# A change to a kernel

A Trainium2 kernel in Tile for eight cores. Each change is traced through the code before it is run; then its result is given, and at the end why.

## The inputs

From the reference program:

~~~python
D_MODEL = 1024
BATCH = 1
SEQ = 512
DEPTH = 2
CHUNK = 64
N_A_LAYERS = DEPTH // 2
N_B_LAYERS = DEPTH - N_A_LAYERS
EPS = 1e-6
MA_HEADS = 8
MA_QK = 64
MA_V = D_MODEL // MA_HEADS
MA_CONV = 4
MA_QK_COLS = 2 * MA_HEADS * MA_QK
MA_PROJ = MA_QK_COLS + 2 * D_MODEL + 2 * MA_HEADS
SB_HEADS = 16
SB_DIM = D_MODEL // SB_HEADS
SB_BLOCK = 128
PEER_HEADS = 8
PEER_NKEYS = 128
PEER_EXPERTS = PEER_NKEYS * PEER_NKEYS
PEER_QDIM = 256
PEER_TOPK = 16
PEER_BLOCK = 128
kernel_name = 'hybrid_mlstm_stickbreaking_peer'
_drawn_inputs = setup_float32
def setup_float32(seed: int = 0) -> dict:
    key = jax.random.key(0)
    ks = jax.random.split(key, 24)
    f32 = jnp.float32
    d = D_MODEL
    def nrm(k, shape, scale):
        return jax.random.normal(k, shape, f32) * scale
    def gain(k, shape):
        return 1.0 + 0.02 * jax.random.normal(k, shape, f32)
    if_base = jnp.concatenate([jnp.zeros((MA_HEADS,), f32), jnp.linspace(3.0, 6.0, MA_HEADS, dtype=f32)])
    return {
        'x': nrm(ks[0], (BATCH, SEQ, d), 1.0),
        'c': nrm(ks[1], (BATCH, d), 1.0),
        'ada_w': nrm(ks[2], (DEPTH, d, 6 * d), 0.5 * d ** -0.5),
        'ada_b': nrm(ks[3], (DEPTH, 6 * d), 0.01),
        'norm_mix_g': gain(ks[4], (DEPTH, d)),
        'norm_ffn_g': gain(ks[5], (DEPTH, d)),
        'ma_w_in': nrm(ks[6], (N_A_LAYERS, d, MA_PROJ), d ** -0.5),
        'ma_conv_w': nrm(ks[7], (N_A_LAYERS, MA_CONV, MA_QK_COLS), MA_CONV ** -0.5),
        'ma_b_if': if_base + nrm(ks[8], (N_A_LAYERS, 2 * MA_HEADS), 0.1),
        'ma_hnorm_g': gain(ks[9], (N_A_LAYERS, MA_HEADS, MA_V)),
        'ma_w_out': nrm(ks[10], (N_A_LAYERS, d, d), d ** -0.5),
        'kv_ada_w': nrm(ks[11], (d, 2 * d), 0.5 * d ** -0.5),
        'kv_ada_b': nrm(ks[12], (2 * d,), 0.01),
        'kv_norm_g': gain(ks[13], (d,)),
        'kv_w': nrm(ks[14], (d, 2 * d), d ** -0.5),
        'k_norm_g': gain(ks[15], (SB_DIM,)),
        'sb_w_q': nrm(ks[16], (N_B_LAYERS, d, d), d ** -0.5),
        'sb_q_norm_g': gain(ks[17], (N_B_LAYERS, SB_DIM)),
        'sb_w_out': nrm(ks[18], (N_B_LAYERS, d, d), d ** -0.5),
        'peer_w_q': nrm(ks[19], (DEPTH, d, PEER_HEADS * PEER_QDIM), d ** -0.5),
        'peer_sub_keys': nrm(ks[20], (DEPTH, 2, PEER_NKEYS, PEER_QDIM // 2), (PEER_QDIM // 2) ** -0.5),
        'peer_u': nrm(ks[21], (DEPTH, PEER_EXPERTS, d), d ** -0.5),
        'peer_v': nrm(ks[22], (DEPTH, PEER_EXPERTS, d), PEER_HEADS ** -0.5),
    }
def setup_float32(seed=0):
    import zlib
    import numpy as np
    out = dict(_drawn_inputs(seed))
    spreads = {}
    factors = {'ada_b': 3.67,
     'norm_mix_g': 7.136,
     'norm_ffn_g': 4.581,
     'ma_hnorm_g': 8.0,
     'kv_ada_b': 8.0,
     'kv_norm_g': 8.0,
     'k_norm_g': 8.0,
     'sb_q_norm_g': 8.0}
    for name, (base, spread) in spreads.items():
        noise = np.random.default_rng([zlib.crc32(name.encode()), seed]).standard_normal(out[name].shape)
        drawn = base * np.exp(spread * noise) if base else spread * noise
        out[name] = __import__('jax').numpy.asarray(drawn.astype(out[name].dtype))
    for name, factor in factors.items():
        out[name] = (out[name] * factor).astype(out[name].dtype)
    return out
def setup_inputs():
    return {k: jnp.asarray(v).astype(jnp.bfloat16) for k, v in setup_float32(0).items()}
~~~

## The kernel

This version passes the check below. Parts that the changes do not touch are left out, as marked.

~~~python
from concourse import mybir, bass
from concourse.kernels.custom_comms.mesh import (
    tile_mesh_allgather_device,
    tile_mesh_alltoall_device,
    tile_mesh_reducescatter_device,
)
DEBUG = False
RG = [list(range(8))]
BF = mybir.dt.bfloat16
F16 = mybir.dt.float16
F32 = mybir.dt.float32
I32 = mybir.dt.int32
ALU = mybir.AluOpType
ACT = mybir.ActivationFunctionType
AX = mybir.AxisListType
EPS = 1e-6
LNEXP = "natural_log_exp_and_others"
GELU = "gelu_and_others"
E8 = ("core_a", "core_b", "hbm")
def input_shard_spec():
    return {
        "ada_w": (None, None, E8),
        "ada_b": (None, E8),
        "kv_ada_w": (None, E8),
        "kv_ada_b": (E8,),
        "ma_hnorm_g": (None, E8, None),
        "sb_w_q": (None, None, E8),
        "peer_u": (None, E8, None),
        "peer_v": (None, E8, None),
    }
def kernel(tc, ins, outs):
    nc = tc.nc
    pid = nc.partition_id()
    V, S, T, P = nc.vector, nc.scalar, nc.tensor, nc.gpsimd
    ld = nc.sync.dma_start
    def dbg(name, ap):
        if DEBUG:
            d = nc.dram_tensor("dbg_" + name, list(ap.shape), ap.dtype)
            nc.sync.dma_start(out=d[tuple(slice(None) for _ in ap.shape)], in_=ap)
    from contextlib import ExitStack
    DI = mybir.DependencyInfo
    NOSYNC = DI(mybir.DependencyClass.NoSync, mybir.DependencyReason.DATA)
    SYNC = DI(mybir.DependencyClass.Sync, mybir.DependencyReason.DATA)
    tabs = {"pre": None, "cur": []}
    def use_set(name):
        p = S.preload_act_table_set(name)
        for i in tabs["cur"]:
            tc.add_manual_dep(p.ins, i.ins.name, NOSYNC, reason="table set order")
        if tabs["pre"] is not None:
            tc.add_manual_dep(p.ins, tabs["pre"].ins.name, NOSYNC, reason="table set order")
        tabs["pre"], tabs["cur"] = p, []
    def tact(*a, **k):
        i = S.activation(*a, **k)
        tc.add_manual_dep(i.ins, tabs["pre"].ins.name, NOSYNC, reason="table set order")
        tabs["cur"].append(i)
        return i
    def behind(i, j):
        tc.add_manual_dep(i.ins, j.ins.name, NOSYNC, reason="issue order")
        return i
    last, nxt = {}, {}
    chain = []
    def bulk(out, in_):
        i = ld(out=out, in_=in_)
        if len(chain) < 3:
            tc.add_manual_dep(i.ins, last["gs"].ins.name, SYNC, reason="prefetch after the all-gather")
        else:
            tc.add_manual_dep(i.ins, chain[-3].ins.name, SYNC, reason="prefetch depth")
        chain.append(i)
        return i
    with ExitStack() as top:
        const = top.enter_context(tc.sbuf_pool(name="const", bufs=1))
        big = top.enter_context(tc.sbuf_pool(name="big", bufs=1))
        bv = top.enter_context(tc.sbuf_pool(name="bv", bufs=1))
        res = top.enter_context(tc.sbuf_pool(name="res", bufs=1))
        ps = top.enter_context(tc.psum_pool(name="ps", bufs=2))
        ps4 = top.enter_context(tc.psum_pool(name="ps4", bufs=4))
        def bank(name, tag, dt=F32, shape=(128, 512)):
            return (ps4 if tag == "mm" else ps).tile(list(shape), dt, name=name, tag=tag)
        stc = const.tile([8, 128], BF, name="stc")
        ld(out=stc[:], in_=ins["c"][0].rearrange("(k p) -> k p", p=128))
        st = const.tile([128, 128], BF, name="st")
        V.memset(st[:], 0.0)
        ld(out=st[0:12, :], in_=ins["ada_b"][:, :].rearrange("l (b p) -> (l b) p", p=128))
        aw = big.tile([128, 8, 1024], BF, name="aw", tag="wq0")
# ... lines 85 to 87 left out
        idf = const.tile([128, 128], F32, name="idf")
        P.memset(idf[:], 0.0)
        P.affine_select(out=idf[:], in_=idf[:], compare_op=ALU.not_equal, fill=1.0, base=0, pattern=[[-1, 128]], channel_multiplier=1)
        idb = const.tile([128, 128], BF, name="idb")
        V.tensor_copy(out=idb[:], in_=idf[:])
        idh = const.tile([128, 128], F16, name="idh")
        V.tensor_copy(out=idh[:], in_=idf[:])
# ... lines 95 to 98 left out
        bif = const.tile([1, 16], BF, name="bif")
        ldp(out=bif[:], in_=ins["ma_b_if"][:, :])
        warm = const.tile([128, 512], BF, name="warm")
        V.memset(warm[:], 0.5)
        def warm_up(n, after=None):
            for _ in range(n):
                pw = bank("pw", "u")
                m = T.matmul(pw[:], lhsT=warm[:, 0:128], rhs=warm[:], start=True, stop=True)
                if after is not None:
                    behind(m, after)
        warm_up(4)
        pair = const.tile([128, 128], F32, name="pair")
        onesf = const.tile([128, 128], F32, name="onesf")
        V.memset(onesf[:], 1.0)
        one_row = onesf[0:1, :]
        one16 = const.tile([1, 512], F16, name="one16")
        V.memset(one16[:], 1.0)
        epsc = const.tile([128, 1], F32, name="epsc")
        V.memset(epsc[:], EPS)
        cols = const.tile([128, 128], F32, name="cols")
        cols2 = const.tile([128, 128], F32, name="cols2")
        adaG = [const.tile([128, 8, 6], F32, name="adaG0"), const.tile([128, 48], F32, name="adaG1")]
        adaK = const.tile([128, 16], F32, name="adaK")
        cs2 = const.tile([128, 8, 2], F16, name="cs2")
        a1k = const.tile([128, 8], F32, name="a1k")
        adaG1 = const.tile([128, 8, 8], F32, name="adaGx")
        kTs = const.tile([128, 2, 2, 128], BF, name="kTs")
        wout = big.tile([128, 8, 1024], BF, name="wout", tag="wout")
        uT = big.tile([128, 8, 2048], BF, name="uT", tag="uT")
        w1 = big.tile([128, 8, 384], BF, name="w1")
        wq1, wkv = w1[:, :, 0:128], w1[:, :, 128:384]
        ws1 = w1[:].bitcast(F16)
        x_own = res.tile([128, 512], F32, name="x_own")
        def u_load(L, t, es):
            for e in es:
                bulk(out=t[:, e, :], in_=ins["peer_u"][L][e * 128 : (e + 1) * 128, :])
        def src(un, e):
            return un[e // 8][:, e % 8] if isinstance(un, list) else un[:, e]
        def u_transpose(un, uT, es, after=None, eng=lambda e: V if e % 2 else S, cafter=None, vafter=None):
            for e in es:
                pt = bank("ptu", "u", BF, (128, 8, 128))
                for k in range(8):
                    t = T.transpose(pt[:, k, :], src(un, e)[:, k * 128 : (k + 1) * 128], idb[:])
                    if after is not None:
                        behind(t, after)
                last["ut"] = t
                if eng(e) is V:
                    i = V.tensor_copy(out=uT[:, :, e * 128 : (e + 1) * 128], in_=pt[:])
                    if vafter is not None:
                        behind(i, vafter)
                else:
                    i = S.copy(out=uT[:, :, e * 128 : (e + 1) * 128], in_=pt[:])
                    if cafter is not None:
                        behind(i, cafter)
        def ada_cols(wt, nb, bias, name, after=None):
            pa = bank("pa" + name, "u", F32, (128, nb, 2))
            for b in range(nb):
                for k in range(8):
                    m = T.matmul(pa[:, b, :], lhsT=wt[:, k, b * 128 : (b + 1) * 128], rhs=cs2[:, k, :], start=k == 0, stop=k == 7)
                    if after is not None:
                        behind(m, after)
            o = const.tile([128, nb], F32, name="ada_o" + name)
            V.tensor_add(out=o[:], in0=pa[:, :, 0], in1=bias[:, 0:nb])
            last["ada"] = V.tensor_add(out=o[:], in0=o[:], in1=pa[:, :, 1])
            last["pa"] = m
            return o
        def rstd_of(pool, ssq, n, name):
            r = pool.tile(list(ssq.shape), F32, name=name)
            np_ = ssq.shape[0]
            tact(r[:], ssq, ACT.Ln, bias=epsc[0:np_, :], scale=1.0 / n)
            tact(r[:], r[:], ACT.Exp, scale=-0.5)
            return r
        def bcast_row(pool, vec, name, tag, opool=None):
            vb = pool.tile([128, 4, 2, 64], F32, name="vb" + name, tag="X2")
            V.tensor_copy(out=vb[:], in_=vec.rearrange("p (n k) -> p k n", n=2).unsqueeze(3).to_broadcast([128, 4, 2, 64]))
            pr = bank("pr" + name, "u")
            for k in range(4):
                T.matmul(pr[:, k * 128 : (k + 1) * 128], lhsT=vb[:, k].rearrange("p n t -> p (n t)"), rhs=idf[:], start=True, stop=True)
            o = (opool or pool).tile([128, 512], F32, name="row" + name, tag=tag)
            S.copy(out=o[:], in_=pr[:])
            return o
        def fill_behind(n, i):
            for _ in range(n):
                pw = bank("pw", "t")
                last["fill"] = behind(T.matmul(pw[:], lhsT=warm[:, 0:128], rhs=warm[:], start=True, stop=True), i)
        def own_norm_T(pool, name, fill=0, mid=None):
            junk = pool.tile([128, 512], F32, name="junk" + name, tag="X0")
            ssq = pool.tile([128, 1], F32, name="ssq" + name, tag="ssq")
            last["sq"] = S.activation(junk[:], x_own[:], ACT.Square, accum_out=ssq[:])
            pss = bank("pss" + name, "u", F32, (128, 1))
            pm = T.matmul(pss[:], lhsT=pair[:], rhs=ssq[:], start=True, stop=True)
            if mid:
                mid(pm)
            if fill:
                fill_behind(fill, last["ut"] if mid else pm)
            r = pool.tile([128, 1], F32, name="rs" + name)
            V.tensor_scalar(r[:], pss[:], 1.0 / 1024.0, EPS, ALU.mult, ALU.add)
            P.tensor_tensor(r[:], r[:], nhalf[:], ALU.pow)
            xn = pool.tile([128, 512], F32, name="xn" + name, tag="X1")
            V.tensor_scalar(xn[:], x_own[:], r[:], None, ALU.mult)
            pts = [bank("pT" + name, "mm", F32, (128, 2, 2, 64)) for _ in range(2)]
            for k in range(4):
                last["pT"] = T.transpose(pts[k // 2][:, k % 2].rearrange("p n t -> p (n t)"), xn[:, k * 128 : (k + 1) * 128], idf[:])
                if fill:
                    behind(last["pT"], last["fill"])
            return pts
        def out_proj_residual(pool, yA, w, g, name, after=None):
            py = bank("py" + name, "mm")
            for k in range(8):
                for n in range(2):
                    last["py"] = T.matmul(py[64 * n : 64 * n + 64, :], lhsT=yA[:, k, :], rhs=w[:, k, n * 512 : (n + 1) * 512], start=k == 0, stop=k == 7)
                    if after is not None:
                        behind(last["py"], after)
            tmp = pool.tile([128, 512], F32, name="tmp" + name, tag="X3")
            V.tensor_mul(out=tmp[:], in0=py[:], in1=g[:])
            V.tensor_add(out=x_own[:], in0=x_own[:], in1=tmp[:])
        def v_load(L):
            t = bv.tile([128, 16, 1024], BF, name="vv", tag="vv")
            vs = ins["peer_v"][L].rearrange("(i j) d -> j i d", j=128)
            for i in range(16):
                bulk(out=t[:, i : i + 1, :], in_=vs[:, i : i + 1, :])
            return t
        A = [adaG[0][:].rearrange("p r b -> p (r b)"), adaG[1][:]]
        def g2_rows(L):
            g2 = res.tile([128, 1024], F32, name="g2_%d" % L, tag="g2")
            for n in range(2):
                pr = bank("prg2", "t")
                for k in range(4):
                    last["g2"] = T.matmul(pr[:, k * 128 : (k + 1) * 128], lhsT=A[L][:, 40 + n * 4 + k : 41 + n * 4 + k].to_broadcast([128, 128]), rhs=idf[:], start=True, stop=True)
                S.copy(out=g2[:, n * 512 : (n + 1) * 512], in_=pr[:])
            nxt["g2"] = g2
        with tc.sbuf_pool(name="m0", bufs=1) as m0:
            xnat = m0.tile([128, 4, 1024], BF, name="xnat")
            for a in range(4):
                ld(out=xnat[:, a, :], in_=ins["x"][0][a * 128 : (a + 1) * 128, :])
            win = ins["ma_w_in"][0].rearrange("(k p) e -> p k e", p=128)
            w4 = m0.tile([128, 8, 384], BF, name="w4")
            ld(out=w4[:, :, 0:64], in_=win[:, :, bass.ds(pid * 64, 64)])
            ld(out=w4[:, :, 64:128], in_=win[:, :, bass.ds(pid * 64 + 512, 64)])
            wg16 = m0.tile([128, 8, 16], BF, name="wg16")
            ld(out=wg16[:], in_=win[:, :, 3072:3088])
            hng = m0.tile([128, 128], BF, name="hng")
            xob = m0.tile([128, 512], BF, name="xob")
            kn = m0.tile([128, 2, 2, 128], BF, name="kn")
            un0 = bv.tile([128, 16, 1024], BF, name="un0", tag="vv")
            pcc = bank("pcc", "u", BF, (128, 8))
            i_pcc = T.transpose(pcc[:], stc[:], idb[0:8, 0:8])
            ccol = m0.tile([128, 8], F32, name="ccol")
            V.tensor_copy(out=ccol[:], in_=pcc[:])
            sc = m0.tile([128, 8], F32, name="sc")
# ... lines 249 to 256 left out
            abc = m0.tile([128, 12], F32, name="abc")
# ... lines 258 to 260 left out
            tile_mesh_allgather_device(tc, adaG[0][:], a0[:], "R p f -> S p R f", replica_groups=RG)
            A0 = adaG[0][:].rearrange("p r b -> p (r b)")
            def later(i):
                tc.add_manual_dep(i.ins, last["ada"].ins.name, SYNC, reason="issue order")
                return i
            later(ld(out=w4[:, :, 128:256], in_=win[:, :, bass.ds(pid * 128 + 1024, 128)]))
            later(ld(out=w4[:, :, 256:384], in_=win[:, :, bass.ds(pid * 128 + 2048, 128)]))
# ... lines 268 to 275 left out
            st2 = const.tile([128, 128], BF, name="st2")
# ... lines 277 to 283 left out
            headones = const.tile([128, 128], BF, name="headones")
# ... lines 285 to 287 left out
            negones = const.tile([128, 128], F16, name="negones")
            later(V.memset(negones[:], -1.0))
            negtri = const.tile([128, 128], F16, name="negtri")
            later(P.affine_select(out=negtri[:], in_=negones[:], compare_op=ALU.is_gt, fill=0.0, base=0, pattern=[[-1, 128]], channel_multiplier=1))
            strict01 = const.tile([128, 128], F16, name="strict01")
            later(V.memset(strict01[:], 1.0))
            later(P.affine_select(out=strict01[:], in_=strict01[:], compare_op=ALU.is_gt, fill=0.0, base=0, pattern=[[1, 128]], channel_multiplier=-1))
            utri = const.tile([128, 128], F32, name="utri")
            later(P.affine_select(out=utri[:], in_=onesf[:], compare_op=ALU.is_ge, fill=0.0, base=0, pattern=[[1, 128]], channel_multiplier=-1))
            iota_i = const.tile([128, 128], I32, name="iota_i")
            later(P.iota(iota_i[:], pattern=[[1, 128]], base=0, channel_multiplier=0))
            rank_i = const.tile([128, 112], I32, name="rank_i")
            later(P.iota(rank_i[:, 0:64], pattern=[[1, 64]], base=0, channel_multiplier=0))
            later(P.iota(rank_i[:, 64:112].rearrange("p (a b) -> p a b", b=4), pattern=[[16, 12], [1, 4]], base=64, channel_multiplier=0))
            iota8 = const.tile([128, 128, 8], F16, name="iota8")
            later(P.tensor_copy(out=iota8[:], in_=iota_i[:].unsqueeze(2).to_broadcast([128, 128, 8])))
            nhalf = const.tile([128, 1], F32, name="nhalf")
            later(P.memset(nhalf[:], -0.5))
            xT = m0.tile([128, 8, 512], BF, name="xT")
            ssq = m0.tile([128, 4], F32, name="ssq0")
            for a in range(4):
# ... lines 309 to 311 left out
                jk = m0.tile([128, 1024], BF, name="jk", tag="jk%d" % (a % 2))
# ... lines 313 to 315 left out
                else:
                    behind(V.tensor_copy(out=xT[:, :, a * 128 : (a + 1) * 128], in_=pt[:]), last["ada"])
                    behind(S.activation(jk[:], xnat[:, a, :], ACT.Square, accum_out=ssq[:, a : a + 1]), i_sc)
            pc = bank("pc", "t", BF, (128, 128))
            behind(T.transpose(pc[:], st[:], idb[:]), last["px"])
            behind(V.tensor_copy(out=cols[:], in_=pc[:]), last["ada"])
            rs0 = m0.tile([128, 4], F32, name="rs0")
            lnm = m0.tile([128, 4], F32, name="lnm")
            tact(lnm[:], ssq[:], ACT.Ln, bias=epsc[:], scale=1.0 / 1024.0)
            tact(rs0[:], lnm[:], ACT.Exp, scale=-0.5)
            wgf = m0.tile([128, 8, 2], F32, name="wgf")
            later(V.tensor_copy(out=wgf[:, :, 0:1], in_=wg16[:, :, bass.ds(pid, 1)]))
            later(V.tensor_copy(out=wgf[:, :, 1:2], in_=wg16[:, :, bass.ds(pid + 8, 1)]))
            gb = m0.tile([1, 2], F32, name="gbias")
            later(V.tensor_copy(out=gb[:, 0:1], in_=bif[:, bass.ds(pid, 1)]))
            later(V.tensor_copy(out=gb[:, 1:2], in_=bif[:, bass.ds(pid + 8, 1)]))
            lnc = m0.tile([128, 1], F32, name="lnc")
            V.memset(lnc[:], -2.772588722239781)
            qkp = m0.tile([128, 515], F32, name="qkp")
            v1 = m0.tile([128, 4, 129], F16, name="v1")
            V.memset(v1[:, :, 128:129], 1.0)
            zrow = m0.tile([128, 512], F32, name="zrow", tag="ce")
            later(P.memset(zrow[:], 0.0))
            cmask = m0.tile([128, 128], F32, name="cmask")
            later(P.memset(cmask[:], 0.0))
            later(P.affine_select(out=cmask[:], in_=cmask[:], compare_op=ALU.is_ge, fill=1e30, base=0, pattern=[[1, 128]], channel_multiplier=-1))
            def filler(n, tag="t"):
                for _ in range(n):
                    pw = bank("pw", tag)
                    T.matmul(pw[:], lhsT=warm[:, 0:128], rhs=warm[:], start=True, stop=True)
            nxt["filler"] = filler
            mixer_engines = {mybir.EngineType.PE, mybir.EngineType.Activation, mybir.EngineType.DVE}
            m0_sched = tc.manual_schedule(engines=mixer_engines)
            m0_sched.__enter__()
            filler(4)
            gs = m0.tile([128, 8], F32, name="gs")
            last["gs"] = V.scalar_tensor_tensor(gs[:], A0[:, 8:16], 1.0, cols[:, 16:24], ALU.add, ALU.mult)
            u_load(0, un0, range(16))
            wo0 = ins["ma_w_out"][0].rearrange("(k p) e -> p k e", p=128)
            for k in range(8):
                bulk(out=wout[:, k : k + 1, :], in_=wo0[:, k : k + 1, :])
            wgx = m0.tile([128, 8, 2], F32, name="wgx")
            V.tensor_mul(out=wgx[:], in0=wgf[:], in1=gs[:].unsqueeze(2).to_broadcast([128, 8, 2]))
            wsum = m0.tile([128, 1], F32, name="wsum")
            wg4 = m0.tile([128, 8, 4], F16, name="wg4")
            V.tensor_copy(out=wg4[:, :, 0:2], in_=wgx[:])
            V.tensor_sub(out=wg4[:, :, 2:4], in0=wgx[:], in1=wg4[:, :, 0:2])
            sh16 = m0.tile([128, 8], F16, name="sh16")
            V.tensor_copy(out=sh16[:], in_=A0[:, 0:8])
            w4s = m0.tile([128, 8, 384], F16, name="w4s")
            def scale(k, c0, c1, eng):
                if eng is S:
                    S.activation(w4s[:, k, c0:c1], w4[:, k, c0:c1], ACT.Copy, scale=gs[:, k : k + 1])
                else:
                    V.tensor_scalar(w4s[:, k, c0:c1], w4[:, k, c0:c1], gs[:, k : k + 1], None, ALU.mult)
            pgb = bank("pgb", "u", F32, (1, 2))
            for k in range(8):
                T.matmul(pgb[:], lhsT=A0[:, k : k + 1], rhs=wgf[:, k, :], start=k == 0, stop=k == 7)
            filler(3)
            pg = bank("pg", "t", F32, (128, 4, 4))
            for a in range(4):
                for k in range(8):
                    T.matmul(pg[:, a, :], lhsT=xT[:, k, a * 128 : (a + 1) * 128], rhs=wg4[:, k, :], start=k == 0, stop=k == 7)
            gbr = m0.tile([1, 2], F32, name="gbr")
            V.tensor_add(out=gbr[:], in0=gb[:], in1=pgb[:])
            pgB = bank("pgB", "u", F32, (128, 2))
            T.matmul(pgB[:], lhsT=one_row, rhs=gbr[:], start=True, stop=True)
            for k in range(8):
                scale(k, 0, 128, V)
# ... lines 385 to 393 left out
            Rb = m0.tile([128, 512], F32, name="Rb")
            g4 = m0.tile([128, 4, 4], F32, name="g4")
            V.tensor_mul(out=g4[:], in0=pg[:], in1=rs0[:].unsqueeze(2).to_broadcast([128, 4, 4]))
            gt = m0.tile([128, 4, 2], F32, name="gt")
# ... lines 398 to 400 left out
            fe = m0.tile([128, 4], F32, name="fe")
# ... lines 402 to 413 left out
            lf = m0.tile([128, 4], F32, name="lf")
# ... lines 415 to 420 left out
            cv = m0.tile([128, 512], F32, name="cv")
            V.tensor_scalar(cv[:], qkp[:, 0:512], cols[:, 64:65], wsum[:], ALU.mult, ALU.add)
            Fc = m0.tile([128, 4], F32, name="Fc")
            V.tensor_copy(out=Fc[:], in_=pF[:])
            gcol = m0.tile([128, 4], F32, name="gcol")
# ... lines 426 to 433 left out
            Mb = m0.tile([128, 512], F32, name="Mb")
            V.tensor_tensor_scan(Mb[:], zrow[:], pG[:], 0.0, ALU.add, ALU.max)
            V.scalar_tensor_tensor(cv[:], qkp[:, 3:515], cols[:, 67:68], cv[:], ALU.mult, ALU.add)
            ce = m0.tile([128, 512], F32, name="ce", tag="ce")
            V.tensor_scalar(ce[:], cv[:], -44.0, None, ALU.max)
            dg = m0.tile([128, 4, 128], F32, name="dg")
            P.tensor_add(out=dg[:], in0=Mb[:].rearrange("p (a t) -> p a t", t=128), in1=cmask[:].unsqueeze(1).to_broadcast([128, 4, 128]))
            Ds = [m0.tile([128, 512 - a * 128], F32, name="D%d" % a, tag=["jk0", "jk1", "D2", "D3"][a]) for a in range(4)]
            so = m0.tile([128, 4, 128], F32, name="so")
            def vo_evac(a, pv, j):
                V.scalar_tensor_tensor(v1[:, a, 0:128], pv[:, j, 0:128], rs0[:, a : a + 1], Bv[:, 0:128], ALU.mult, ALU.add)
                V.scalar_tensor_tensor(so[:, a, :], pv[:, j, 128:256], rs0[:, a : a + 1], Bv[:, 128:256], ALU.mult, ALU.add)
            pB = bank("pB", "u", F32, (128, 256))
            for k in range(8):
                T.matmul(pB[:], lhsT=sh16[:, k : k + 1].to_broadcast([128, 128]), rhs=w4[:, k, 128:384], start=k == 0, stop=k == 7)
            Bv = m0.tile([128, 256], F32, name="Bv")
            S.copy(out=Bv[:], in_=pB[:])
            pvs = []
            for a2 in range(2):
# ... lines 453 to 463 left out
            for a in range(4):
                T.matmul(pMc[:, a : a + 1], lhsT=Mb[0:1, a * 128 : (a + 1) * 128], rhs=one_row[:, 0:1], start=True, stop=True)
            for a in range(2):
                vo_evac(a, pvs[0], a)
            qT = m0.tile([64, 512], F16, name="qT")
            kT = m0.tile([64, 512], F16, name="kT")
# ... lines 470 to 478 left out
                tact(Ds[a][:, 0:128], dg[:, a, :], ACT.Exp, bias=gcol[:, a : a + 1], scale=-1.0)
                if a in (1, 2):
                    tact(Ds[a][:, 128:w], Mb[:, (a + 1) * 128 :], ACT.Exp, bias=gcol[:, a : a + 1], scale=-1.0)
            vb = m0.tile([128, 4, 2, 64], F32, name="vbg10", tag="X2")
            g1 = m0.tile([128, 512], F32, name="rowg10", tag="g1row")
            Ws = []
            for a in range(4):
                w = 512 - a * 128
                pS = bank("pS", "mm")
                T.matmul(pS[:, 0:w], lhsT=kT[:, a * 128 : (a + 1) * 128], rhs=qT[:, a * 128 : 512], start=True, stop=True)
                W = m0.tile([128, w], F16, name="W%d" % a)
                V.scalar_tensor_tensor(W[:], pS[:, 0:w], 1.0 / 128.0, Ds[a][:], ALU.mult, ALU.mult)
                Ws.append(W)
            u_transpose(un0, uT, range(0, 1), eng=lambda e: S)
            mcol = m0.tile([128, 4], F32, name="mcol")
            V.tensor_add(out=mcol[:], in0=Fc[:], in1=pMc[:])
            emc = m0.tile([128, 4], F32, name="emc")
# ... lines 496 to 498 left out
            tact(so[:], so[:], ACT.Exp, scale=-1.0)
            P.tensor_mul(out=so[:], in0=so[:], in1=hng[:].unsqueeze(1).to_broadcast([128, 4, 128]))
            yT = m0.tile([128, 8, 64], F16, name="yT")
            pns = [bank("pn", "mm", F32, (128, 2, 129)) for _ in range(2)]
            for b in range(4):
                for a in range(b + 1):
                    T.matmul(pns[b // 2][:, b % 2, :], lhsT=Ws[a][:, (b - a) * 128 : (b - a + 1) * 128], rhs=v1[:, a, :], start=a == 0, stop=a == b)
            V.tensor_copy(out=vb[:], in_=A0[:, 16:24].rearrange("p (n k) -> p k n", n=2).unsqueeze(3).to_broadcast([128, 4, 2, 64]))
            pr = bank("prg10", "u")
            for k in range(4):
                T.matmul(pr[:, k * 128 : (k + 1) * 128], lhsT=vb[:, k].rearrange("p n t -> p (n t)"), rhs=idf[:], start=True, stop=True)
            den = m0.tile([128, 4], F32, name="den")
            for j in range(2):
                V.tensor_copy(out=den[:, 2 * j : 2 * j + 2], in_=pns[j][:, :, 128])
            rec = m0.tile([128, 4], F32, name="rec")
            V.scalar_tensor_tensor(rec[:], den[:], -1.0, den[:], ALU.mult, ALU.max)
            V.tensor_max(out=rec[:], in0=rec[:], in1=emc[:])
            V.reciprocal(rec[:], rec[:])
            sq = m0.tile([128, 4], F32, name="sq")
            u_transpose(un0, uT, range(1, 4), eng=lambda e: V)
            for b in range(4):
                jk2 = m0.tile([128, 128], F32, name="jk2", tag="jk2")
                S.activation(jk2[:], pns[b // 2][:, b % 2, 0:128], ACT.Square, scale=rec[:, b : b + 1], accum_out=sq[:, b : b + 1])
            tact(sq[:], sq[:], ACT.Ln, bias=epsc[:], scale=1.0 / 128.0)
            tact(sq[:], sq[:], ACT.Exp, scale=-0.5)
            V.tensor_mul(out=rec[:], in0=rec[:], in1=sq[:])
            pyTs = [bank("pyT", "t", F16, (128, 256)) for _ in range(2)]
            for b in range(4):
                yb = m0.tile([128, 128], F16, name="yb%d" % b)
# ... lines 528 to 532 left out
            dbg("yT", yT[:])
            yA = m0.tile([128, 8, 64], F16, name="yA")
            tile_mesh_alltoall_device(tc, yA[:], yT[:], replica_groups=RG)
            S.copy(out=g1[:], in_=pr[:])
            pc2 = bank("pc2", "t", BF, (128, 128))
            T.transpose(pc2[:], st2[:], idb[:])
            V.tensor_copy(out=cols2[:], in_=pc2[:])
            for L in range(2):
                pk = bank("pk", "t", BF, (128, 2, 128))
                for h in range(2):
                    T.transpose(pk[:, h, :], kn[:, L, h, :], idb[:])
                V.tensor_copy(out=kTs[:, L], in_=pk[:])
            g2_rows(0)
            u_transpose(un0, uT, range(4, 6))
            m0_sched.__exit__(None, None, None)
            out_proj_residual(m0, yA, wout, g1, "0")
            dbg("x0a", x_own[:])
            wq = [big.tile([128, 4, 2048], BF, name="wq%d" % i, tag="wq%d" % i) for i in range(2)]
            for k in range(8):
                for n in range(2):
                    bulk(out=wq[k // 4][:, k % 4, n * 1024 : (n + 1) * 1024], in_=ins["peer_w_q"][0][k * 128 : (k + 1) * 128, n * 1024 : (n + 1) * 1024])
            aw1 = bv.tile([128, 8, 1024], BF, name="aw1", tag="vv")
            for k in range(8):
                bulk(out=aw1[:, k, 0:768], in_=ins["ada_w"][1][k * 128 : (k + 1) * 128, :])
            for k in range(0, 8, 4):
                bulk(out=aw1[:, k : k + 4, 768:1024], in_=ins["kv_ada_w"][:, :].rearrange("(k p) e -> p k e", p=128)[:, k : k + 4, :])
            nxt["aw1"] = aw1
        def peer(L, wq, uT, vv, mid, after_p, after_q, before2, tail, next_set):
            with tc.sbuf_pool(name="p%d" % L, bufs=1) as p:
                kT = kTs[:, L]
                gs2 = p.tile([128, 8], F32, name="gs2")
# ... lines 564 to 566 left out
                h2 = p.tile([128, 8, 64], F16, name="h2")
# ... lines 568 to 570 left out
                h2f = p.tile([128, 2, 2, 64], F32, name="h2f", tag="X3")
                V.tensor_mul(out=h2f[:], in0=pT[0][:], in1=gv[:, 0:2].unsqueeze(3).to_broadcast([128, 2, 2, 64]))
                V.tensor_add(out=h2v[:, 0:2], in0=h2f[:], in1=sv[:, 0:2].unsqueeze(3).to_broadcast([128, 2, 2, 64]))
                for n in range(2):
                    V.tensor_scalar(h2v[:, 2, n], pT[1][:, 0, n], gs2[:, n * 4 + 2 : n * 4 + 3], A[L][:, 26 + n * 4 : 27 + n * 4], ALU.mult, ALU.add)
# ... lines 576 to 578 left out
                hG = p.tile([128, 8, 8, 64], F16, name="hG", tag="hG")
                tile_mesh_allgather_device(tc, hG[:].rearrange("p r k t -> p r (k t)"), h2[:].rearrange("p k t -> p (k t)"), "R p f -> S p R f", replica_groups=RG)
                dbg("h2_%d" % L, h2[:])
                with tc.manual_schedule(engines={mybir.EngineType.PE, mybir.EngineType.Activation}):
                    qT = p.tile([128, 16, 64], F16, name="qTp", tag="X2")
# ... lines 584 to 598 left out
                    act = p.tile([128, 16, 4, 8, 16], F16, name="act")
                    def phase1(i0, i1, pre=lambda i: None):
                        for i in range(i0, i1):
                            pre(i)
                            pa = bank("pact", "mm", F32, (128, 512))
                            for k in range(8):
                                T.matmul(pa[:].rearrange("p (r t) -> p r t", t=64), lhsT=uT[:, k, i * 128 : (i + 1) * 128], rhs=hG[:, :, k, :], start=k == 0, stop=k == 7)
                            tact(act[:, i].rearrange("p k r t -> p r k t"), pa[:].rearrange("p (r k t) -> p r k t", r=8, k=4), ACT.Gelu)
                    phase1(0, 1, after_p)
                    phase1(1, 4 if L else 2, after_p)
                    sp = p.tile([128, 8, 128], F32, name="sp", tag="X0")
                    sp2 = p.tile([128, 8, 128], F32, name="sp2", tag="X1")
                    vt = p.tile([128, 8, 16], F32, name="vt")
# ... lines 612 to 618 left out
                    cand = p.tile([128, 4, 112], F32, name="cand", tag="X2")
# ... lines 620 to 622 left out
                    c2 = p.tile([128, 4, 112], F32, name="c2", tag="X3")
                    w = p.tile([128, 4, 16], F32, name="w")
# ... lines 625 to 628 left out
                    ii = p.tile([128, 2, 16, 4], I32, name="ii")
                    V.tensor_single_scalar(ii[:].rearrange("p s a c -> p c s a"), v4.bitcast(I32), 127, ALU.bitwise_and)
                    ih = p.tile([128, 2, 16, 4], F16, name="ih")
                    V.tensor_copy(out=ih[:], in_=ii[:])
                    ai = p.tile([128, 2, 16, 4], I32, name="ai")
# ... lines 634 to 636 left out
                    ah = p.tile([128, 2, 64], F16, name="ah")
                    V.tensor_copy(out=ah[:].rearrange("p s (k c) -> p s k c", c=4), in_=ai[:])
                    cat = p.tile([128, 3, 64], F16, name="cat")
                    d = p.tile([128, 4, 16], F32, name="d")
# ... lines 641 to 644 left out
                    for s in range(2):
                        oh = p.tile([128, 16, 64], F16, name="oh", tag="X%d" % s)
# ... lines 647 to 652 left out
                    e1 = p.tile([128, 4, 16], F32, name="e1")
# ... lines 654 to 656 left out
                    z = p.tile([128, 4], F32, name="z")
# ... lines 658 to 665 left out
                    sc = p.tile([128, 3, 64], F16, name="scT")
                    V.tensor_copy(out=sc[:], in_=pc[:])
                    Gr, Gss, Gpair = [], {}, []
                    def gates(g):
                        pc_, q2 = g // 2, g % 2
                        if not q2:
                            Gss[pc_] = p.tile([128, 8, 16, 16], F16, name="Gs", tag="Gs%d" % (pc_ % 2))
                        Gs = Gss[pc_]
                        ts = slice(g * 8, g * 8 + 8)
                        Aq = p.tile([128, 128, 8], F16, name="Aq", tag="X%d" % (2 * q2))
                        Bq = p.tile([128, 128, 8], F16, name="Bq", tag="X%d" % (2 * q2 + 1))
# ... lines 677 to 685 left out
                        if q2:
                            if pc_ % 2 == 0:
                                Gpair.append(p.tile([128, 2, 8, 16, 16], F16, name="Gr%d" % pc_, tag="Gr%d" % pc_))
                            G = Gpair[-1][:, pc_ % 2]
# ... lines 690 to 701 left out
                for k in range(4):
                    W = act[:, :, k]
                    for i0 in range(0, 16, 4):
                        V.tensor_mul(out=W[:, i0 : i0 + 4], in0=W[:, i0 : i0 + 4], in1=Gr[k].rearrange("p r i t -> p i r t")[:, i0 : i0 + 4])
                D = p.tile([128, 512], F16, name="D")
                for k in range(4):
                    W = act[:, :, k]
                    for n in range(2):
# ... lines 710 to 712 left out
                        pt = p.tile([128, 512], F16, name="pt", tag="pt%d" % n)
# ... lines 714 to 718 left out
        def after_q0():
# ... lines 720 to 728 left out
            nxt["un"] = [big.tile([128, 8, 1024], BF, name="un1%d" % i, tag="wq%d" % i) for i in range(2)]
            for i in range(2):
                for e in range(8):
                    bulk(out=nxt["un"][i][:, e, :], in_=ins["peer_u"][1][(i * 8 + e) * 128 : (i * 8 + e + 1) * 128, :])
        def fold1(p):
            gq = res.tile([128, 8], F32, name="gq")
            V.scalar_tensor_tensor(gq[:], A[1][:, 8:16], 1.0, cols[:, 24:32], ALU.add, ALU.mult)
            gk = res.tile([128, 8], F32, name="gk")
            V.scalar_tensor_tensor(gk[:], adaK[:, 8:16], 1.0, cols2[:, 48:56], ALU.add, ALU.mult)
            shq = res.tile([128, 8], F16, name="shq")
            V.tensor_copy(out=shq[:], in_=A[1][:, 0:8])
            shk = res.tile([128, 8], F16, name="shk")
# ... lines 741 to 746 left out
            brow1 = res.tile([1, 384], F16, name="brow1")
            S.copy(out=brow1[:], in_=pb1[:])
            for k in range(8):
                V.tensor_scalar(ws1[:, k, 0:128], wq1[:, k, :], gq[:, k : k + 1], None, ALU.mult)
                V.tensor_scalar(ws1[:, k, 128:384], wkv[:, k, :], gk[:, k : k + 1], None, ALU.mult)
            qg = res.tile([128, 1], F32, name="qg")
            V.tensor_scalar(qg[:], cols2[:, 80:81], 0.125, None, ALU.mult)
            nxt["m1"] = (brow1, qg)
            nxt["uT1"] = big.tile([128, 8, 2048], BF, name="uT_1", tag="uT")
        def tail0(p, k, D):
            if k < 3:
                es = [range(0, 2), range(2, 4), range(4, 6)][k]
                u_transpose(nxt["un"], nxt["uT1"], es, after=last["po"], eng=lambda e: S)
            if k == 3:
                V.tensor_add(out=x_own[:], in0=x_own[:], in1=D[:])
                dbg("x0p", x_own[:])
        def u0_mid(pm):
            u_transpose(un0, uT, range(6, 8), after=last["py"], eng=lambda e: S, cafter=last["sq"])
            u_transpose(un0, uT, range(8, 10), after=pm, eng=lambda e: S, cafter=last["sq"])
        def u0_step(i):
            r = {0: range(10, 12), 1: range(12, 13), 2: range(13, 14), 3: range(14, 16)}.get(i, ())
            u_transpose(un0, uT, r, eng=lambda e: S)
            if i == 3:
                bulk(out=wkv[:, :, 0:128], in_=kvw[:, :, bass.ds(pid * 128, 128)])
                bulk(out=wkv[:, :, 128:256], in_=kvw[:, :, bass.ds(pid * 128 + 1024, 128)])
                bulk(out=wq1, in_=ins["sb_w_q"][0].rearrange("(k p) e -> p k e", p=128))
                nxt["wout"] = big.tile([128, 8, 1024], BF, name="wout_1", tag="wout")
                wo1 = ins["sb_w_out"][0].rearrange("(k p) e -> p k e", p=128)
                for k in range(0, 8, 2):
                    bulk(out=nxt["wout"][:, k : k + 2, :], in_=wo1[:, k : k + 2, :])
        peer(0, wq, uT, lambda: nxt["v"], u0_mid, u0_step, after_q0, fold1, tail0, LNEXP)
        u_transpose(nxt["un"], nxt["uT1"], range(6, 12), after=last["po"], vafter=last["pt"])
        with tc.sbuf_pool(name="m1", bufs=1) as m1:
            pT = own_norm_T(m1, "m1")
            xh = m1.tile([128, 8, 64], F16, name="xh")
            xhv = xh[:].rearrange("p (n k) t -> p k n t", n=2)
            V.tensor_copy(out=xhv[:, 0:2], in_=pT[0][:])
            S.copy(out=xhv[:, 2:4], in_=pT[1][:])
            xG = m1.tile([128, 8, 8, 64], F16, name="xG")
            tile_mesh_allgather_device(tc, xG[:].rearrange("p r k t -> p r (k t)"), xh[:].rearrange("p k t -> p (k t)"), "R p f -> S p R f", replica_groups=RG)
            u_transpose(nxt["un"], nxt["uT1"], range(12, 16), after=last["pT"])
            last["ut13"] = last["ut"]
            wq1_ = [big.tile([128, 4, 2048], BF, name="wq_1%d" % i, tag="wq%d" % i) for i in range(2)]
            for k in range(8):
                for n in range(2):
                    bulk(out=wq1_[k // 4][:, k % 4, n * 1024 : (n + 1) * 1024], in_=ins["peer_w_q"][1][k * 128 : (k + 1) * 128, n * 1024 : (n + 1) * 1024])
            v1_ = v_load(1)
            brow1, qg = nxt["m1"]
            def proj_T(j, name):
                pp = bank(name, "mm")
                T.matmul(pp[:], lhsT=brow1[:, j * 128 : (j + 1) * 128], rhs=one16[:], start=True, stop=False)
                for k in range(8):
                    behind(T.matmul(pp[:].rearrange("p (r t) -> p r t", t=64), lhsT=ws1[:, k, j * 128 : (j + 1) * 128], rhs=xG[:, :, k, :], start=False, stop=k == 7), last["ut13"])
                return pp
            qkT = []
            for j in range(2):
                pp = proj_T(j, "pqk")
                sq = m1.tile([128, 512], BF, name="sq%d" % j)
                S.activation(sq[:], pp[:], ACT.Square)
                pss = bank("pss1", "t")
                T.matmul(pss[:], lhsT=headones[:], rhs=sq[:], start=True, stop=True)
                rs = m1.tile([128, 512], F32, name="rsq%d" % j)
                tact(rs[:], pss[:], ACT.Ln, bias=epsc[:], scale=1.0 / 64.0)
                tact(rs[:], rs[:], ACT.Exp, scale=-0.5)
                o = m1.tile([128, 512], F16, name="qkT%d" % j)
# ... lines 812 to 815 left out
            vT = m1.tile([128, 512], F16, name="vT")
# ... lines 817 to 820 left out
            vn = m1.tile([128, 4, 128], F16, name="vn")
# ... lines 822 to 826 left out
            for h in range(2):
                hp = slice(64 * h, 64 * h + 64)
                for a in range(3, -1, -1):
                    w = 512 - 128 * a
                    pz = bank("pz", "t" if h else "mm")
                    T.matmul(pz[:, 0:w], lhsT=qkT[1][hp, a * 128 : (a + 1) * 128], rhs=qkT[0][hp, a * 128 :], start=True, stop=True)
                    sp = m1.tile([128, w], F32, name="sp%d_%d" % (a, h))
                    tact(sp[:], pz[:, 0:w], ACT.Softplus)
                    Lm = m1.tile([128, w], F16, name="Lm%d_%d" % (a, h))
# ... lines 836 to 840 left out
            for h in range(2):
                hp = slice(64 * h, 64 * h + 64)
                for a in (range(4) if h else range(3, -1, -1)):
                    w = 512 - 128 * a
                    pb = bank("pb", "mm")
                    T.matmul(pb[:, 0:w], lhsT=qkT[1][hp, a * 128 : (a + 1) * 128], rhs=qkT[0][hp, a * 128 :], start=True, stop=False)
                    for b in range(a, 4):
                        T.matmul(pb[:, (b - a) * 128 : w], lhsT=negtri[:] if b == a else negones[:], rhs=Ls[b, h][:], start=False, stop=b == 3)
                    sp = sps[a, h]
                    V.tensor_sub(out=sp[:], in0=pb[:, 0:w], in1=sp[:])
                    aT = m1.tile([128, w], F16, name="aT%d_%d" % (a, h))
# ... lines 852 to 854 left out
                for a in range(4):
                    last["po1"] = T.matmul(po[hp, a * 128 :], lhsT=vn[:, a, 64 * h : 64 * h + 64], rhs=aTs[a, h][:], start=a == 0, stop=a == 3)
            oT = m1.tile([128, 8, 64], F16, name="oT")
            V.tensor_copy(out=oT[:].rearrange("p r t -> p (r t)"), in_=po[:])
            dbg("oT", oT[:])
            oA = m1.tile([128, 8, 64], F16, name="oA")
            tile_mesh_alltoall_device(tc, oA[:], oT[:], replica_groups=RG)
            m1_sched = tc.manual_schedule(engines={mybir.EngineType.PE})
            m1_sched.__enter__()
            nxt["g1"] = bcast_row(m1, A[1][:, 16:24], "g11", "g1row", res)
            g2_rows(1)
            fill_behind(2, last["g2"])
            m1_sched.__exit__(None, None, None)
            out_proj_residual(m1, oA, nxt["wout"], nxt["g1"], "1", last["fill"])
            fill_behind(8, last["py"])
            dbg("x1a", x_own[:])
        def tail1(f, k, D):
            if k % 2 == 0:
                return
            hb = k // 2
            xo = f.tile([64, 512], BF, name="xo%d" % hb, tag="X%d" % hb)
            for n in range(2):
                r = slice(64 * n + 32 * hb, 64 * n + 32 * hb + 32)
                V.tensor_add(out=xo[32 * n : 32 * n + 32, :], in0=x_own[r, :], in1=D[r, :])
            xa = f.tile([64, 8, 512], BF, name="xall%d" % hb, tag=["hG", "Gr0"][hb])
            tile_mesh_allgather_device(tc, xa[:], xo[:], "R p f -> S p R f", replica_groups=RG)
            for n in range(2):
                (nc.scalar if n else nc.sync).dma_start(out=outs[0][0].rearrange("(r h t) (n f) -> h n t r f", h=2, t=32, n=2)[hb, n], in_=xa[32 * n : 32 * n + 32])
        peer(1, wq1_, nxt["uT1"], lambda: v1_, lambda: None, lambda i: None, lambda: None, lambda p: None, tail1, LNEXP)
~~~

## The check

Each version is built for the chip and then run in the instruction-level simulator with its race detector on. The run must end, and the outputs must be finite and agree with the reference within bounds. A version can fail by a data race, a semaphore race, a deadlock, NaN or inf, wrong values, a read of memory that it has not written, or a refusal by the build. The simulator fills memory that was never written with NaN and refuses most reads of bytes that still belong to an earlier tile. Tile gives a tile its slot at its first write; tiles of one tag take their slots in the order in which the code first writes them, while other ready work may be reordered; a deadlock over slots is found when the kernel is built.

## Change 1, to the kernel above

~~~diff
--- before.py
+++ after.py
@@ -168,15 +168,6 @@
             tact(r[:], ssq, ACT.Ln, bias=epsc[0:np_, :], scale=1.0 / n)
             tact(r[:], r[:], ACT.Exp, scale=-0.5)
             return r
-        def bcast_row(pool, vec, name, tag, opool=None):
-            vb = pool.tile([128, 4, 2, 64], F32, name="vb" + name, tag="X2")
-            V.tensor_copy(out=vb[:], in_=vec.rearrange("p (n k) -> p k n", n=2).unsqueeze(3).to_broadcast([128, 4, 2, 64]))
-            pr = bank("pr" + name, "u")
-            for k in range(4):
-                T.matmul(pr[:, k * 128 : (k + 1) * 128], lhsT=vb[:, k].rearrange("p n t -> p (n t)"), rhs=idf[:], start=True, stop=True)
-            o = (opool or pool).tile([128, 512], F32, name="row" + name, tag=tag)
-            S.copy(out=o[:], in_=pr[:])
-            return o
         def fill_behind(n, i):
             for _ in range(n):
                 pw = bank("pw", "t")
@@ -219,14 +210,17 @@
                 bulk(out=t[:, i : i + 1, :], in_=vs[:, i : i + 1, :])
             return t
         A = [adaG[0][:].rearrange("p r b -> p (r b)"), adaG[1][:]]
-        def g2_rows(L):
+        rows_d = [nc.dram_tensor("gate_rows%d" % L, [2, 1024], F32) for L in range(2)]
+        def gate_rows(L):
+            g1 = res.tile([128, 512], F32, name="g1_%d" % L, tag="g1")
             g2 = res.tile([128, 1024], F32, name="g2_%d" % L, tag="g2")
+            ws = [ld(out=rows_d[L][i].rearrange("(k p) -> p k", p=128), in_=A[L][:, c : c + 8]) for i, c in enumerate((16, 40))]
             for n in range(2):
-                pr = bank("prg2", "t")
-                for k in range(4):
-                    last["g2"] = T.matmul(pr[:, k * 128 : (k + 1) * 128], lhsT=A[L][:, 40 + n * 4 + k : 41 + n * 4 + k].to_broadcast([128, 128]), rhs=idf[:], start=True, stop=True)
-                S.copy(out=g2[:, n * 512 : (n + 1) * 512], in_=pr[:])
-            nxt["g2"] = g2
+                r = ld(out=g1[64 * n : 64 * n + 64, :], in_=rows_d[L][0:1, n * 512 : (n + 1) * 512].to_broadcast([64, 512]))
+                tc.add_manual_dep(r.ins, ws[0].ins.name, SYNC, reason="row written")
+            r = ld(out=g2[:], in_=rows_d[L][1:2, :].to_broadcast([128, 1024]))
+            tc.add_manual_dep(r.ins, ws[1].ins.name, SYNC, reason="row written")
+            nxt["g1"], nxt["g2"] = g1, g2
         with tc.sbuf_pool(name="m0", bufs=1) as m0:
             xnat = m0.tile([128, 4, 1024], BF, name="xnat")
             for a in range(4):
@@ -350,6 +344,7 @@
             filler(4)
             gs = m0.tile([128, 8], F32, name="gs")
             last["gs"] = V.scalar_tensor_tensor(gs[:], A0[:, 8:16], 1.0, cols[:, 16:24], ALU.add, ALU.mult)
+            gate_rows(0)
             u_load(0, un0, range(16))
             wo0 = ins["ma_w_out"][0].rearrange("(k p) e -> p k e", p=128)
             for k in range(8):
@@ -479,8 +474,6 @@
                 tact(Ds[a][:, 0:128], dg[:, a, :], ACT.Exp, bias=gcol[:, a : a + 1], scale=-1.0)
                 if a in (1, 2):
                     tact(Ds[a][:, 128:w], Mb[:, (a + 1) * 128 :], ACT.Exp, bias=gcol[:, a : a + 1], scale=-1.0)
-            vb = m0.tile([128, 4, 2, 64], F32, name="vbg10", tag="X2")
-            g1 = m0.tile([128, 512], F32, name="rowg10", tag="g1row")
             Ws = []
             for a in range(4):
                 w = 512 - a * 128
@@ -503,10 +496,7 @@
             for b in range(4):
                 for a in range(b + 1):
                     T.matmul(pns[b // 2][:, b % 2, :], lhsT=Ws[a][:, (b - a) * 128 : (b - a + 1) * 128], rhs=v1[:, a, :], start=a == 0, stop=a == b)
-            V.tensor_copy(out=vb[:], in_=A0[:, 16:24].rearrange("p (n k) -> p k n", n=2).unsqueeze(3).to_broadcast([128, 4, 2, 64]))
-            pr = bank("prg10", "u")
-            for k in range(4):
-                T.matmul(pr[:, k * 128 : (k + 1) * 128], lhsT=vb[:, k].rearrange("p n t -> p (n t)"), rhs=idf[:], start=True, stop=True)
+            u_transpose(un0, uT, range(1, 3), eng=lambda e: V)
             den = m0.tile([128, 4], F32, name="den")
             for j in range(2):
                 V.tensor_copy(out=den[:, 2 * j : 2 * j + 2], in_=pns[j][:, :, 128])
@@ -515,7 +505,7 @@
             V.tensor_max(out=rec[:], in0=rec[:], in1=emc[:])
             V.reciprocal(rec[:], rec[:])
             sq = m0.tile([128, 4], F32, name="sq")
-            u_transpose(un0, uT, range(1, 4), eng=lambda e: V)
+            filler(3, "u")
             for b in range(4):
                 jk2 = m0.tile([128, 128], F32, name="jk2", tag="jk2")
                 S.activation(jk2[:], pns[b // 2][:, b % 2, 0:128], ACT.Square, scale=rec[:, b : b + 1], accum_out=sq[:, b : b + 1])
@@ -533,7 +523,6 @@
             dbg("yT", yT[:])
             yA = m0.tile([128, 8, 64], F16, name="yA")
             tile_mesh_alltoall_device(tc, yA[:], yT[:], replica_groups=RG)
-            S.copy(out=g1[:], in_=pr[:])
             pc2 = bank("pc2", "t", BF, (128, 128))
             T.transpose(pc2[:], st2[:], idb[:])
             V.tensor_copy(out=cols2[:], in_=pc2[:])
@@ -542,10 +531,9 @@
                 for h in range(2):
                     T.transpose(pk[:, h, :], kn[:, L, h, :], idb[:])
                 V.tensor_copy(out=kTs[:, L], in_=pk[:])
-            g2_rows(0)
-            u_transpose(un0, uT, range(4, 6))
+            u_transpose(un0, uT, range(3, 6))
             m0_sched.__exit__(None, None, None)
-            out_proj_residual(m0, yA, wout, g1, "0")
+            out_proj_residual(m0, yA, wout, nxt["g1"], "0")
             dbg("x0a", x_own[:])
             wq = [big.tile([128, 4, 2048], BF, name="wq%d" % i, tag="wq%d" % i) for i in range(2)]
             for k in range(8):
@@ -761,10 +749,11 @@
                 V.tensor_add(out=x_own[:], in0=x_own[:], in1=D[:])
                 dbg("x0p", x_own[:])
         def u0_mid(pm):
-            u_transpose(un0, uT, range(6, 8), after=last["py"], eng=lambda e: S, cafter=last["sq"])
-            u_transpose(un0, uT, range(8, 10), after=pm, eng=lambda e: S, cafter=last["sq"])
+            u_transpose(un0, uT, range(6, 8), after=last["py"], eng=lambda e: S)
+            behind(pm, last["ut"])
+            u_transpose(un0, uT, range(8, 9), after=pm, eng=lambda e: S, cafter=last["sq"])
         def u0_step(i):
-            r = {0: range(10, 12), 1: range(12, 13), 2: range(13, 14), 3: range(14, 16)}.get(i, ())
+            r = {0: range(9, 11), 1: range(11, 13), 2: range(13, 15), 3: range(15, 16)}.get(i, ())
             u_transpose(un0, uT, r, eng=lambda e: S)
             if i == 3:
                 bulk(out=wkv[:, :, 0:128], in_=kvw[:, :, bass.ds(pid * 128, 128)])
@@ -776,6 +765,7 @@
                     bulk(out=nxt["wout"][:, k : k + 2, :], in_=wo1[:, k : k + 2, :])
         peer(0, wq, uT, lambda: nxt["v"], u0_mid, u0_step, after_q0, fold1, tail0, LNEXP)
         u_transpose(nxt["un"], nxt["uT1"], range(6, 12), after=last["po"], vafter=last["pt"])
+        gate_rows(1)
         with tc.sbuf_pool(name="m1", bufs=1) as m1:
             pT = own_norm_T(m1, "m1")
             xh = m1.tile([128, 8, 64], F16, name="xh")
@@ -859,12 +849,7 @@
             dbg("oT", oT[:])
             oA = m1.tile([128, 8, 64], F16, name="oA")
             tile_mesh_alltoall_device(tc, oA[:], oT[:], replica_groups=RG)
-            m1_sched = tc.manual_schedule(engines={mybir.EngineType.PE})
-            m1_sched.__enter__()
-            nxt["g1"] = bcast_row(m1, A[1][:, 16:24], "g11", "g1row", res)
-            g2_rows(1)
-            fill_behind(2, last["g2"])
-            m1_sched.__exit__(None, None, None)
+            fill_behind(9, last["po1"])
             out_proj_residual(m1, oA, nxt["wout"], nxt["g1"], "1", last["fill"])
             fill_behind(8, last["py"])
             dbg("x1a", x_own[:])
~~~

### Trace

1. The hunks in diff order.
 - `bcast_row` is removed (tag `X2`, bank `u`).
 - `g2_rows` becomes `gate_rows`: DRAM `gate_rows0/1` of [2,1024] F32, and `res` tiles `g1` (2 KiB per partition) and `g2` (4 KiB). There are five SP DMAs per call, with Sync edges.
 - `gate_rows(0)` is inserted after `last["gs"]`.
 - In m0 the tiles `vb` and `g1`, the `pr` matmuls and the late `S.copy` go.
 - The blocks of `un0` are regrouped to 1–2 and 3–5, with `filler(3, "u")` between.
 - `out_proj_residual` takes `nxt["g1"]`.
 - `u0_mid` transposes blocks 6–7, adds `behind(pm, last["ut"])`, then transposes block 8. `u0_step` is regrouped.
 - `gate_rows(1)` follows the first `peer`.
 - In m1 the row building and its manual schedule are replaced by `fill_behind(9, last["po1"])`.

2. Removed names. `bcast_row` had one printed caller, in m1, and it is removed. m0's inlined copy goes with its tiles. `last["g2"]` was read by the m1 `fill_behind(2, last["g2"])`, also gone. `nxt["g1"]` is set by `gate_rows(0)` before m0's `out_proj_residual` and by `gate_rows(1)` before m1's. Every printed use has a writer.

3. Do the rows hold the same values? The old g1 was a matmul of `vb[:, k]` against `idf`, giving row (n,t), column k*128+j the value A[j, 16+4n+k]. The new write is `rows_d[L][i].rearrange("(k p) -> p k", p=128)` from `A[L][:, c : c + 8]`, so DRAM element k*128+p holds A[p, c+k]. The read into partitions 64n..64n+63 takes elements n*512..n*512+511. At n=1, column 130 this is element 642 = 5*128+2, hence A[2, 21]. The old form gives n=1, k=1, j=2: A[2, 16+4+1] = A[2, 21]. For g2, column 1023 is element 1023, hence A[127, 47]; the old n=1, k=3 gave 40+4+3 = 47. Values agree.

4. Are the DRAM accesses ordered and legal? The write is [128,8] on both sides, F32 to F32, so there is no cast and HWDGE may carry it. The slowest dim is 128, so k=16; 1024 one-element descriptors are 64 per engine, far under 65,535. The Trainium skill's DMA page says two DMAs on one queue are unordered and that the reader must wait for the writer's semaphore. `tc.add_manual_dep(r.ins, ws[0].ins.name, SYNC, ...)` does that for both halves of g1, and `ws[1]` does it for g2. The two layers use separate tensors. The broadcast repeats a source only, which that page permits. `A[0]` comes from the all-gather's tile `adaG[0]`, a tracked access. `A[1]` is filled in `after_q0`, partly left out; `fold1` reads its columns 0:16 inside the first peer, before `gate_rows(1)`.

5. Slots of `g1` and `g2`, bufs=1. `g1_1` follows `g1_0`, whose reader is `V.tensor_mul(out=tmp[:], in0=py[:], in1=g[:])` in m0. `g2_1` follows `g2_0`, read in the first peer's left-out lines. Both sets of readers precede `gate_rows(1)` in the code, so the waits point backwards. In space, `res` swaps `g1row` (2 KiB) for `g1` (2 KiB), and m0 and m1 lose tiles. Nothing grows.

6. m0 under the manual schedule. After the `pns` matmuls, blocks 1 and 2 take `u` banks and are evacuated on V, emitted before `den`. The three fillers write `pw` in `u` banks after them; each is written and never read. Block 0 went first and blocks 3–5 come after `kTs`. The bulk chain loads all 16 blocks of `un0`, waiting only on `gs` and earlier links. V meets the two copies in the same order in which PE fills the banks, so no cycle arises here.

7. Coverage of `uT`: 0 | 1–2 | 3–5 | 6–7 | 8 | then step 0: 9–10, step 1: 11–12, step 2: 13–14, step 3: 15. That is sixteen blocks, each once. `phase1` at i reads block i after `pre(i)`; by i=3 everything is emitted, and blocks 0–8 precede i=0. No unwritten block is read.

8. m1. `last["po1"]` is a matmul emitted earlier, so the nine fillers in tag `t` look backwards, and `out_proj_residual(..., last["fill"])` follows the last of them. These edges close.

9. The new edge in `u0_mid`. `behind(i, j)` calls `add_manual_dep(i.ins, j.ins.name, ...)`, making i the later one, as `bulk` does with `chain[-3]`. So `behind(pm, last["ut"])` makes `pm` wait. What is `last["ut"]` then? `u_transpose` sets it with `last["ut"] = t`, so after `range(6, 8)` it is the last of block 7's eight transposes, an instruction emitted after `pm`. This is an edge from an earlier instruction to a later one. Does anything lead back from block 7 to `pm`?

10. Explicit edges first. Blocks 6 and 7 have `after=last["py"]`, older than `pm`, and `cafter` is gone, so their S copies need not follow the square. Only block 8 has `after=pm`. No printed manual edge closes a loop.

11. Slots next. `pss = bank("pss" + name, "u", F32, (128, 1))` is in tag `u`, and `pt = bank("ptu", "u", ...)` is in the same tag, pool `ps`, bufs=2. The first write of `pss` is `pm`. The code's order of first writes in tag `u` is therefore `pss` (by `pm`), block 6's `pt`, block 7's `pt`, block 8's `pt`. Tile keeps the first writes of one tag in that order, so block 6's first transpose comes after `pm`, and so does block 7's. But `pm` now waits for block 7's last transpose. That is `pm` → block 7 → its slot → `pm`.

12. Does the second slot help? `pss` takes one slot and block 6 the other, but block 6's first transpose comes after `pm` whatever slot is free, and so does block 7's. The slot of `pss` frees only after `V.tensor_scalar(r[:], pss[:], ...)`, which needs `pm`, which needs block 7. The cycle remains. It would vanish only if blocks 6 and 7 could be written ahead of `pss`, and the tag order excludes that.

13. Is the path taken? `mid(pm)` runs in `own_norm_T` when `mid` is given, and the first peer passes `u0_mid`. The call itself is in left-out lines 564–566, but `u0_mid(pm)` takes exactly the argument that `own_norm_T` hands over, and blocks 6–8 are transposed nowhere else.

14. Weighing. The DRAM rows are ordered and correctly laid out, and the regrouping covers all blocks. The single fault found is the forward edge `behind(pm, last["ut"])` against tag `u`'s order of first writes. It does not depend on timing and would be met while slots are given out, at the build, before any value is computed. The forecast is a deadlock.

Verdict before the run: it deadlocks (chance of passing: 20 in 100).

### Result

The version deadlocked.

~~~text
concourse.bass_interp.DeadlockException: Deadlock detected!
Tile aw1_850 (needed by I-851, InstDMACopy from kernel.py::63) is waiting for a slot of tag 'vv' of pool 'bv' (bufs=1); all of that tag's slots are held by un0_188.
If the tiles on a line above must be live at the same time, raise bufs= for their tag or give some of them another tag.
Core 0, ins I-854, InstDMACopy from kernel.py::63 deadlocked waiting for instruction I-851, InstDMACopy from kernel.py::63 to complete in instruction I-854
Core 0, ins I-855, InstDMACopy from kernel.py::63 deadlocked waiting for instruction I-852, InstDMACopy from kernel.py::63 to complete in instruction I-855
Core 0, ins I-871, InstMatmult from kernel.py::180 deadlocked waiting for instruction I-890, InstMatmult from kernel.py::141 to start in instruction I-871
Core 0, ins I-873, InstMatmult from kernel.py::141 deadlocked waiting for instruction I-871, InstMatmult from kernel.py::180 to start in instruction I-873
Core 0, ins I-874, InstMatmult from kernel.py::141 deadlocked waiting for instruction I-871, InstMatmult from kernels/til
~~~

## Trying a fix

Steps 9 to 12 found it. I-871 (line 180) is `pm`, waiting for I-890, a transpose of line 141; I-873 and I-874, also line 141, wait for I-871. The `aw1_850` line is the consequence: `un0_188` still awaits those transposes. The message is cut.

~~~diff
--- before.py
+++ after.py
@@ -535,4 +535,5 @@
             m0_sched.__exit__(None, None, None)
             out_proj_residual(m0, yA, wout, nxt["g1"], "0")
+            u_transpose(un0, uT, range(6, 8), after=last["py"], eng=lambda e: S)
             dbg("x0a", x_own[:])
             wq = [big.tile([128, 4, 2048], BF, name="wq%d" % i, tag="wq%d" % i) for i in range(2)]
@@ -750,5 +751,4 @@
                 dbg("x0p", x_own[:])
         def u0_mid(pm):
-            u_transpose(un0, uT, range(6, 8), after=last["py"], eng=lambda e: S)
             behind(pm, last["ut"])
             u_transpose(un0, uT, range(8, 9), after=pm, eng=lambda e: S, cafter=last["sq"])
~~~

Blocks 6 and 7 now take their `u` banks before `pss`, so `behind(pm, last["ut"])` points backwards and the intended order on TensorE stays. `pss` waits only for block 6's S copy, which needs nothing from `pm`. Coverage, bank count and space are unchanged. The remaining risk is a fault that the deadlock hid, chiefly in the DRAM rows or the left-out lines; their ordering edges look complete. Chance of passing: 85 in 100.

The patched version passed the check.

The patched version passed in the simulator; it was not run on a chip. The pass confirms that the order of tracing was the fault, and the patch cures it: `pm` stays behind block 7, and no part of the change is given up. "`pss` waits only for block 6's S copy" holds for its slot alone: `pm` also waits for the square that fills `ssq` and for block 7's transposes. No run tested the DRAM rows alone.

## Why change 1 failed

The rule that decides, given with the check, is that tiles of one tag are first written in the order in which the code writes them. Before the change `pm` had no edge to a later transpose: blocks 6 and 7 stood behind `last["py"]` and blocks 8 and 9 behind `pm`, so the manual edges and the order of tag `u` pointed the same way.

On a chip. The build stops while the instructions are being ordered, so no program exists and nothing reaches a chip.

The trace in hindsight. The forecast was right. Steps 9 and 11 decided it and hold: the first found the forward edge, the second the order of tag `u`. Step 10 rightly excluded a loop made of manual edges alone.

Step 13 rested on left-out lines 564–566 for the call of `u0_mid`; the wait of `pm` for a later transpose settles that the path is taken. Step 7 leaned on likely `phase1` calls in left-out lines, and step 4 on the partly left-out `after_q0`. The patched version keeps the DRAM rows and transposes each block once, so its pass closes both doubts as far as the check goes.

To carry over. When a change adds a manual ordering edge to an instruction that first writes a pool tile, check whether its target was traced later and writes a tile of the same tag that is itself first written later; the tag's order of first writes then closes a cycle that no manual edge shows.
